# A change to a kernel

A Trainium2 kernel in raw Bass. Each change is traced through the code before it is run; then its result is given, and at the end why.

## The inputs

From the reference program:

~~~python
D_MODEL = 1024
BATCH = 1
SEQ = 512
DEPTH = 1
N_MEM = 256
CONV_CH = D_MODEL
CONV_WIDTH = 31
N_HEADS = 8
HEAD_DIM = D_MODEL // N_HEADS
ATTN_W = N_HEADS * HEAD_DIM
IDX_HEADS = 8
IDX_DIM = 64
TOPK_MAX = 256
Q_BLOCK = 128
X_HEADS = 4
X_HEAD_DIM = 128
X_W = X_HEADS * X_HEAD_DIM
D_FF = 4 * D_MODEL
EPS = 1e-6
IN_SIZES = (CONV_CH, CONV_CH, ATTN_W, ATTN_W, ATTN_W, IDX_HEADS * IDX_DIM, IDX_DIM, IDX_HEADS, D_MODEL, D_MODEL)
IN_WIDTH = sum(IN_SIZES)
ML_HEADS = 4
ML_QK = 64
ML_V = 128
ML_CONV = 4
ML_CHUNK = 64
MLA_HEADS = 8
MLA_NOPE = 64
MLA_ROPE = 32
MLA_V = 64
MLA_Q_RANK = 256
MLA_KV_RANK = 128
ROPE_THETA = 10000.0
D_FF_2 = 4 * D_MODEL
ML_WIDTH = ML_HEADS * ML_V
MLA_WIDTH = MLA_HEADS * MLA_V
MIX_WIDTH = ML_WIDTH + MLA_WIDTH
QK_COLS = 2 * ML_HEADS * ML_QK
GATE_COLS = 2 * ML_HEADS
IN_WIDTH_2 = QK_COLS + 2 * ML_WIDTH + GATE_COLS + MLA_Q_RANK + MLA_KV_RANK + MLA_ROPE
_drawn_inputs = setup_inputs
def setup_inputs(seed=0):
    out = dict(first_inputs(seed))
    for name, value in second_inputs(seed + 1).items():
        if name != "x":
            out[name + "_2"] = value
    return out
def setup_inputs(seed=0):
    import zlib
    import numpy as np
    out = dict(_drawn_inputs(seed))
    spreads = {}
    factors = {'norm_mix_g': 3.359,
     'b_gate': 8.0,
     'conv_ln_g': 5.128,
     'conv_ln_b': 5.342,
     'norm_x_g': 8.0,
     'norm_mem_g': 8.0,
     'conv_b_2': 15.195,
     'q_norm_2': 7.379,
     'kv_norm_2': 2.695,
     'norm_ffn_g': 4.187,
     'ml_head_norm_2': 7.511}
    for name, (base, spread) in spreads.items():
        noise = np.random.default_rng([zlib.crc32(name.encode()), seed]).standard_normal(out[name].shape)
        drawn = base * np.exp(spread * noise) if base else spread * noise
        out[name] = jnp.asarray(drawn.astype(out[name].dtype))
    for name, factor in factors.items():
        out[name] = (out[name] * factor).astype(out[name].dtype)
    return out
~~~

## The kernel

This version passes the check below. Parts that the changes do not touch are left out, as marked.

~~~python
from contextlib import ExitStack
import numpy as np
import concourse.bass as bass
from concourse import mybir
ALU = mybir.AluOpType
ACT = mybir.ActivationFunctionType
AX = mybir.AxisListType
F32 = mybir.dt.float32
F32R = mybir.dt.float32r
I32 = mybir.dt.int32
P = 128
D = 1024
KB = D // P
T = 512
# ... lines 15 to 20 left out
HEADS = 8
IDX_HEADS = 8
IDX_DIM = 64
TOPK = 128
XH = 4
ML_HEADS = 4
ML_QK = 64
ML_V = 128
ML_TAPS = 4
MLA_HEADS = 8
NOPE = 64
ROPE = 32
MLA_V = 64
FF_GROUPS = 4
RING = 4
# ... lines 36 to 51 left out
O = {}
_n = 0
for _name, _count in OUTS:
    O[_name] = _n
    _n += _count
DVE_FROM = O["CO"]
# ... lines 58 to 68 left out
CONSTS = [("ident", P), ("ones", P), ("bias", T), ("maskT", P), ("misc", 8)]
# ... lines 70 to 77 left out
PI_SAFE = float(np.nextafter(np.float32(np.pi), np.float32(0)))
PI_HI = 6.28125
PI_MID = float(np.float32(np.floor((TWO_PI - PI_HI) * 2.0 ** 21) / 2.0 ** 21))
PI_LO = float(np.float32(TWO_PI - PI_HI - PI_MID))
# ... lines 82 to 101 stand in the diff
            return ctx.enter_context(nc.semaphore(name))
        def at(name, shape, offset, dt=F32):
            return nc.alloc_sbuf_tensor_at(name, shape, dt, offset=offset)
        W0, A0, B0, C0 = 2048, 34816, 67584, 101376
# ... lines 106 to 109 left out
        a_hi = at("a_hi", [P, KB, T], A0, F32R)
        a_lo = at("a_lo", [P, KB, T], A0 + 16384, F32R)
        b_hi = at("b_hi", [P, KB, T], B0, F32R)
        b_lo = at("b_lo", [P, KB, T], B0 + 17408, F32R)
# ... lines 114 to 116 left out
        conv_io = at("conv_io", [P, KB, T], B0 + 17408)
# ... lines 118 to 123 left out
        rstd = at("rstd", [P, T], QK0)
        ssq = at("ssq", [P, T], QK0 + 2048)
        sq = at("sq", [P, 2, T], QK0 + 4096)
# ... lines 127 to 155 left out
        ln_rstd = at("ln_rstd", [P, T], small0 + 480)
        ln_sq = at("ln_sq", [P, KB, T], B0)
# ... lines 158 to 175 left out
        kh = at("kh", [P, MLA_HEADS, T], C0)
# ... lines 177 to 180 left out
        krT = at("krT", [P, T], B0 + 26624)
# ... lines 182 to 192 left out
        ffy = at("ffy", [P, KB, T], C0 + 16384)
# ... lines 194 to 199 left out
        ones = con("ones", P)
        eps = con("misc", 1, EPS_COL)
        ps = [ctx.enter_context(nc.psum_tensor(f"bank{i}", [P, 512], F32)) for i in range(8)]
        STAT = 4
# ... lines 204 to 207 left out
        evac_act = sem("evac_act")
        evac_dve = sem("evac_dve")
# ... lines 210 to 214 left out
        sems = {n: sem(n) for n in SEMAPHORES.split()}
# ... lines 216 to 218 left out
        DSA_G, X_G, MLA_G = 0, HEADS, HEADS + XH
# ... lines 220 to 252 left out
                sp.wait_ge(sems["y_written"], i + 1)
# ... lines 254 to 257 left out
            nc.gpsimd.memset(conv_in[:, :, 0:PAD], 0.0).then_inc(sems["pad_zeroed"], 1)
# ... lines 259 to 264 left out
        def _(pe):
            def mm(o, l, r, start=True, stop=True):
                return nc.tensor.matmul(o, l, r, start=start, stop=stop)
# ... lines 268 to 276 left out
            def chunk(c, slot, o, bank, hi, lo, width=T, ready=None, base=0, first=None, ks=range(KB)):
                if ks[0] == 0:
                    pe.wait_ge(w_lo_done, c + 1)
                    if o is not None:
                        bank_free(o, first)
                for k in ks:
                    if ready is not None:
                        pe.wait_ge(ready, base + k + 1)
                    m = three(ps[bank][:, 0:width], w_slot(w_hi, slot, k), w_slot(w_lo, slot, k),
                              hi[:, k, 0:width], lo[:, k, 0:width], k == 0, k == KB - 1)
                if ks[-1] == KB - 1:
                    m.then_inc(chunk_done, 1)
            def stage(name, n, hi, lo, width=T, ready=None, base=0):
                c0, o0 = CH[name], O[name]
# ... lines 291 to 317 left out
            def stat(n, bank, parts, width=T):
                for k, (s, v, part) in enumerate(parts):
                    if s is not None:
                        pe.wait_ge(s, v)
                    m = mm(ps[bank][:, 0:width], ones, part, k == 0, k == len(parts) - 1)
                m.then_inc(sems["stat_ready"], 1)
            def attend(G0, n_heads, score, value, hook=None):
                n_units = 4 * n_heads
                def scores(n):
                    U, G, qb = 4 * G0 + n, G0 + n // 4, n % 4
                    if U >= 2:
                        pe.wait_ge(sems["p_ready"], U - 1)
                    score(G, qb, ps[4 + U % 2][:, 0:keys_of(G, qb)]).then_inc(sems["s_ready"], 1)
                def turn(n):
                    U, G, qb = 4 * G0 + n, G0 + n // 4, n % 4
                    pe.wait_ge(sems["p_scaled"], U + 1)
                    if U >= 2:
                        pe.wait_ge(sems["pT_copied"], U - 1)
# ... lines 336 to 338 left out
                    m.then_inc(sems["pT_ready"], 1)
                def values_out(n):
                    U, G, qb = 4 * G0 + n, G0 + n // 4, n % 4
                    pe.wait_ge(sems["pT_copied"], U + 1)
# ... lines 343 to 348 left out
                    m.then_inc(sems["pv_done"], 1)
# ... lines 350 to 373 left out
            m.then_inc(sems["wi_turned"], 1)
            for n in range(3 * IDX_HEADS):
                qb, h = 1 + n // IDX_HEADS, n % IDX_HEADS
# ... lines 377 to 380 left out
                   kiT[r, 0:(qb + 1) * P]).then_inc(sems["logits_ready"], 1)
# ... lines 382 to 385 left out
            def qk_chunk(n, ks=range(KB)):
# ... lines 387 to 389 left out
                chunk(c, c % RING, None, n % 2, a_hi, a_lo, ks=ks)
            def conv_out_chunk(j, ks=range(KB)):
                c = CH["CO"] + j
                if ks[0] == 0 and j < 2:
                    pe.wait_ge(evac_act, DVE_FROM)
                elif ks[0] == 0:
                    pe.wait_ge(evac_dve, j - 1)
                chunk(c, c % RING, None, j % 2, b_hi, b_lo, ready=sems["convact_ready"] if j == 0 else None, ks=ks)
            def dsa_score(G, qb, o):
                pe.wait_ge(evac_act, O["ATT"] + 2 * G + 2)
                return mm(o, qT[:, G % 2, qb * P:(qb + 1) * P], kT[:, G % 2, 0:(qb + 1) * P])
            def dsa_hook(n):
                filler, ks = (n - 2) // 2, range(4 * (n % 2), 4 * (n % 2) + 4)
                if 0 <= filler < 2 * (HEADS - 2):
# ... lines 404 to 420 stand in the diff
                conv_out_chunk(j)
            pe.wait_ge(sems["ln_root"], 1)
            pe.wait_ge(evac_dve, KB)
            stage("AO", KB, c_hi, c_lo, ready=sems["o_ready"])
            stage("MX", KB, a_hi, a_lo, ready=sems["mix_ready"])
            def xq_chunk(h, ks=range(KB)):
                if ks[0] == 0:
                    last = O["QX"] + (h - RING if h < XH - 1 else 0)
                    pe.wait_ge(evac_dve, last + 1 - DVE_FROM)
                chunk(CH["QX"] + h, (CH["QX"] + h) % RING, None, (3, 0, 1, 3)[h], b_hi, b_lo,
                      ready=sems["hg_ready"] if h == 0 else None, ks=ks)
# ... lines 432 to 436 left out
            stat(2, STAT, [(sems["ssq_added"], KB, ssq[:, :])])
            xq_chunk(1, range(4))
            def x_score(G, qb, o):
                h = G - X_G
                pe.wait_ge(evac_dve, O["QX"] + h + 1 - DVE_FROM)
# ... lines 442 to 445 left out
            for j in range(XH):
                c = CH["OX"] + j
                pe.wait_ge(w_lo_done, c + 1)
                for r in range(2):
# ... lines 450 to 454 left out
                        m = three(ps[o % RING][:, :], w_slot(w_hi, c % RING, r * XH + k),
                                  w_slot(w_lo, c % RING, r * XH + k), xo_hi[:, k, :], xo_lo[:, k, :],
                                  k == 0, k == XH - 1)
# ... lines 458 to 476 stand in the diff
            stage("CKV", 1, a_hi, a_lo)
            stage("KR", 1, a_hi, a_lo)
            pe.wait_ge(sems["rt_done"], 1)
            for tb in range(TB):
                m = nc.tensor.transpose(ps[6][:, tb * P:(tb + 1) * P], ssq[:, tb * P:(tb + 1) * P], ident)
            m.then_inc(sems["rt_turned"], 1)
            stage("QK", 4, a_hi, a_lo)
            stat(6, STAT, [(sems["cq_squared"], k + 1, cq_sq[:, k, :]) for k in range(2)])
            stat(7, 5, [(sems["cq_squared"], 3, cq_sq[:, 2, :])])
            token_major(CH["VM"], O["VM"], TB, a_hi, a_lo)
            stage("OM", 4, a_hi, a_lo)
# ... lines 488 to 508 left out
            m.then_inc(sems["kv_keys_done"], 1)
# ... lines 510 to 516 left out
            pe.wait_ge(sems["gates_done"], 1)
# ... lines 518 to 521 left out
            m.then_inc(sems["gates_turned"], 1)
            pe.wait_ge(evac_dve, O["WO"] - DVE_FROM)
            pe.wait_ge(sems["gcols_done"], 1)
            pe.wait_ge(sems["rstd_ready"], 8)
            pe.wait_ge(sems["late_landed"], 32)
            pe.wait_ge(sems["qk_silu"], 4)
            num, dn, shared = ps[0], ps[1], ps[3]
            def ml_step(h, st):
# ... lines 530 to 545 left out
                if 4 <= st < 4 + TB:
# ... lines 547 to 553 left out
                    mm(num[:, jb * P:T], v_ml[:, jb, h * ML_V:(h + 1) * ML_V], part, jb == 0, jb == TB - 1)
                    mm(dn[:, jb * P:T], ones, part, jb == 0, jb == TB - 1).then_inc(sems["ml_out"], 1)
                if st == 10:
                    pe.wait_ge(sems["ml_sq"], h + 1)
                    mm(dn[:, :], ones, ml_square[:, :]).then_inc(sems["ml_sum"], 1)
            def ml_hook(n):
                for h in range(ML_HEADS):
# ... lines 561 to 568 stand in the diff
            attend(MLA_G, MLA_HEADS, mla_score,
                   lambda G, kb: v_mla[:, kb, (G - MLA_G) * MLA_V:(G - MLA_G + 1) * MLA_V], ml_hook)
            for n in range(4 * MLA_HEADS, ML_END):
                ml_hook(n)
            for j in range(KB):
                c, o = CH["WO"] + j, O["WO"] + j
                pe.wait_ge(w_lo_done, c + 1)
                if j == 0:
                    pe.wait_ge(sems["o_ready"], MLA_G + MLA_HEADS)
                bank_free(o)
                order = [k for k in range(KB) if k != ML_HEADS - 1] + [ML_HEADS - 1]
                for k in order:
                    if j == 0 and k < ML_HEADS:
                        pe.wait_ge(sems["ml_ready"], k + 1)
                    m = three(ps[o % RING][:, :], w_slot(w_hi, c % RING, k), w_slot(w_lo, c % RING, k),
# ... lines 584 to 594 stand in the diff
            rounded = [0]
            def round_chunk(c, slot, turn):
                act.wait_ge(raw_landed[slot], 16 * turn)
                if not isinstance(c, int) or c >= RING:
                    act.wait_ge(chunk_done, c - (RING - 1))
                A.copy(w_hi[:, slot, :], w_raw[:, slot, :]).then_inc(w_hi_done, 1)
            def round_to(c):
                while rounded[0] <= min(c + AHEAD, CHUNKS - 1):
# ... lines 603 to 610 stand in the diff
                A.copy(dst, ps[o % RING][rows, 0:width]).then_inc(evac_act, 1)
            def attend(G0, n_heads, hook=None, after=None):
                n_units = 4 * n_heads
                def exps(n):
                    U, G, qb = 4 * G0 + n, G0 + n // 4, n % 4
                    act.wait_ge(sems["s_masked"], U + 1)
                    if U >= 2:
                        act.wait_ge(sems["pT_ready"], U - 1)
                    r = slice(0, keys_of(G, qb))
                    A.activation(probs[:, U % 2, r], ps[4 + U % 2][:, r], ACT.Exp, bias=negmax[:, U % 2:U % 2 + 1],
                                 scale=-1.0, accum_out=rowsum[:, U % 2:U % 2 + 1]).then_inc(sems["p_ready"], 1)
                def turned(n):
                    U, G, qb = 4 * G0 + n, G0 + n // 4, n % 4
                    act.wait_ge(sems["pT_ready"], U + 1)
                    if U >= 2:
                        act.wait_ge(sems["pv_done"], U - 1)
                    r = slice(0, keys_of(G, qb))
                    A.copy(probsT[:, U % 2, r], ps[6 + U % 2][:, r]).then_inc(sems["pT_copied"], 1)
                def out_hi(G):
                    o, hi, _ = out_of(G)
                    act.wait_ge(sems["pv_done"], 4 * (G + 1))
# ... lines 632 to 679 left out
            for n in range(3 * IDX_HEADS):
                qb = 1 + n // IDX_HEADS
                act.wait_ge(sems["logits_ready"], n + 1)
                if n >= 2:
                    act.wait_ge(sems["score_added"], n - 1)
                A.activation(relu[:, n % 2, 0:(qb + 1) * P], ps[6 + n % 2][:, 0:(qb + 1) * P], ACT.Relu,
                             scale=float(IDX_DIM) ** -0.5).then_inc(sems["relu_ready"], 1)
            for j in range(16):
# ... lines 688 to 692 left out
                else:
                    A.copy(conv_in[:, j // 2, PAD:PAD + T], ps[o % RING][:, :]).then_inc(evac_act, 1)
# ... lines 695 to 705 left out
            def empty_qk(n):
# ... lines 707 to 709 left out
                dst = (qT if n % 2 == 0 else kT)[:, (n // 2) % 2, :]
                A.copy(dst, ps[n % 2][:, :]).then_inc(evac_act, 1)
            def dsa_hook(n):
                filler = (n - 2) // 2
                if n % 2 == 0 and filler >= 0:
# ... lines 715 to 735 stand in the diff
            act.wait_ge(sems["pv_done"], 4 * X_G)
            act.dma_start(res[:, :, :], xT).then_inc(x_again, 16)
            for j in range(CO_BESIDE, KB):
                round_to(CH["CO"] + j)
            for j in range(KB):
                round_to(CH["AO"] + j)
                act.wait_ge(sems["mix_added"], j + 1)
                A.copy(a_hi[:, j, :], gate_c[:, j, :]).then_inc(sems["mix_hi"], 1)
            def residual(e, hset, i, gain, dst_hi, done, src=None, gain_g=None):
                src = res if src is None else src
# ... lines 746 to 753 stand in the diff
                        act.wait_ge(sems["ssqg_added"], i)
                    A.activation(sq_g[:, :], src[:, i, :], ACT.Square, scale=gain_g).then_inc(sems["res_sqg"], 1)
            for j in range(KB):
                round_to(CH["MX"] + j)
                residual(0, 0, j, col("norm_x_g", j), b_hi, (evac_dve, O["MX"] + j + 1 - DVE_FROM))
            round_to(CH["QX"])
            root(2, rstd[:, :], STAT, 1.0 / D)
# ... lines 761 to 769 left out
            def ff_group(name, s, g, last=None, beside=None):
                c0, o0 = CH[name], O[name]
# ... lines 772 to 785 left out
                                act.wait_ge(sems["f_ready"], f - 1)
# ... lines 787 to 791 left out
            def feed_forward(name, s, last, beside=None):
                ff_group(name, s, 0, beside=beside)
                with act.Fori(1, FF_GROUPS - 1) as g:
                    ff_group(name, s, g)
                rounded[0] = CH[name] + 16 * (FF_GROUPS - 1) + AHEAD
                ff_group(name, s, FF_GROUPS - 1, last)
            act.wait_ge(sems["pv_done"], 4 * MLA_G)
            act.dma_start(posi[NOPE:NOPE + ROPE, :], pos_in.to_broadcast([ROPE, T])).then_inc(sems["late_landed"], 16)
            act.dma_start(sel[0:ML_HEADS, :], sel_in).then_inc(sems["late_landed"], 16)
            rr = slice(NOPE, NOPE + ROPE)
# ... lines 802 to 812 left out
            act.wait_ge(sems["mean2"], 1)
# ... lines 814 to 822 left out
                         ).then_inc(sems["gate_step"], 1)
            A.copy(gt[g4, 1, :], krT[32:32 + ML_HEADS, :]).then_inc(sems["gate_step"], 1)
            act.wait_ge(sems["gate_step"], 2)
            A.activation(gt[g4, 2, :], gt[g4, 1, :], ACT.Abs, bias=col("b_gates_2", 1, p1=ML_HEADS)
                         ).then_inc(sems["gate_step"], 1)
            act.wait_ge(sems["gate_step"], 3)
            A.activation(gt[g4, 2, :], gt[g4, 2, :], ACT.Exp, scale=-1.0).then_inc(sems["gate_step"], 1)
            act.wait_ge(sems["gate_step"], 4)
            A.activation(gt[g4, 2, :], gt[g4, 2, :], ACT.Ln, bias=con("misc", 1, ONE_COL, p1=ML_HEADS)
                         ).then_inc(sems["gate_step"], 1)
            A.copy(rot[NOPE:NOPE + ROPE, 1, :], krT[96:128, :]).then_inc(sems["kr_moved"], 1)
# ... lines 834 to 837 left out
            for i in range(3):
                act.wait_ge(sems["cn_scaled"], i + 1)
                A.copy(cn_hi[:, i, :], cq[:, i, :]).then_inc(sems["cn_hi_done"], 1)
# ... lines 841 to 844 left out
            for j in range(4):
                round_to(CH["OM"] + j)
                act.wait_ge(evac_dve, O["OM"] + j + 1 - DVE_FROM)
                A.activation(ogate[:, j, :], ogate[:, j, :], ACT.Sigmoid).then_inc(sems["o_gated"], 1)
            for h in range(MLA_HEADS):
                c, o = CH["UQ"] + h // 4, O["UQ"] + h
                round_to(c)
                act.wait_ge(chunk_done, c + 1)
                A.copy(qh[0:NOPE, h, :], ps[o % RING][0:NOPE, :])
                if h >= 2:
# ... lines 855 to 860 stand in the diff
                    act.wait_ge(sems["ml_rows"], 2 * h + 1)
                    if h >= 1:
                        act.wait_ge(sems["ml_diag"], TB * h)
                    A.copy(mrow[:, :], ps[3][:, :]).then_inc(sems["ml_mrow"], 1)
                if st == 1:
# ... lines 866 to 868 left out
                    A.activation(floor_[:, :], ps[3][:, :], ACT.Exp, scale=-1.0).then_inc(sems["ml_fl"], 1)
# ... lines 870 to 893 left out
                if st == 12:
                    act.wait_ge(sems["ml_gated"], h + 1)
                    A.copy(a_hi[:, h, :], hml[:, h % 2, :]).then_inc(sems["ml_hi"], 1)
# ... lines 897 to 901 left out
            attend(MLA_G, MLA_HEADS, after=ml_hook)
            for n in range(4 * MLA_HEADS, ML_END):
                ml_hook(n)
            for j in range(KB):
                round_to(CH["WO"] + j)
                residual(3, None, j, None, None, (evac_dve, O["WO"] + j + 1 - DVE_FROM), src=mixed)
# ... lines 908 to 914 stand in the diff
        @block.vector
        def _(dve):
            V = nc.vector
            def inverse(n, t):
                dve.wait_ge(sems["stat_root"], n + 1)
                V.reciprocal(t, t).then_inc(sems["rstd_ready"], 1)
                dve.wait_ge(sems["rstd_ready"], n + 1)
            def out_lo(G):
                o, hi, lo = out_of(G)
                dve.wait_ge(sems["o_hi"], G + 1)
                V.tensor_tensor(lo, o, hi.bitcast(F32), ALU.subtract).then_inc(sems["o_ready"], 1)
            def attend(G0, n_heads, hook=None):
                n_units = 4 * n_heads
                def mask(n):
                    U, G, qb = 4 * G0 + n, G0 + n // 4, n % 4
                    b = U % 2
                    dve.wait_ge(sems["s_ready"], U + 1)
                    if U >= 2:
                        dve.wait_ge(sems["p_ready"], U - 1)
# ... lines 934 to 937 left out
                def normalise(n):
                    U, G, qb = 4 * G0 + n, G0 + n // 4, n % 4
                    b = U % 2
                    dve.wait_ge(sems["p_ready"], U + 1)
                    p = probs[:, b, 0:keys_of(G, qb)]
                    V.reciprocal(rowinv[:, b:b + 1], rowsum[:, b:b + 1]).then_inc(sems["p_inv"], 1)
                    dve.wait_ge(sems["p_inv"], U + 1)
                    V.tensor_scalar(p, p, rowinv[:, b:b + 1], None, ALU.mult).then_inc(sems["p_scaled"], 1)
# ... lines 946 to 958 left out
                            ).then_inc(sems["gains_ready"], 1)
# ... lines 960 to 969 left out
            dve.wait_ge(sems["wi_turned"], 1)
# ... lines 971 to 973 left out
            for n in range(3 * IDX_HEADS):
                qb, h = 1 + n // IDX_HEADS, n % IDX_HEADS
# ... lines 976 to 1004 left out
            dve.wait_ge(sems["pad_zeroed"], 1)
            with dve.Fori(0, KB // 2) as r:
                def blk(t, e, a, b):
                    return t[:, bass.ds(2 * r + e, 1), a:b].rearrange("p o n -> p (o n)")
                for e in range(2):
                    dve.wait_ge(evac_act, 4 * r + (O["C"] + 2 * e + 2))
                    u = blk(conv_in, e, PAD, PAD + T)
                    V.tensor_tensor(u, u, blk(conv_io, e, 0, T), ALU.mult).then_inc(sems["gated"], 1)
                for k in range(TAPS):
                    for e in range(2):
# ... lines 1015 to 1017 left out
                        if k == 0:
                            dve.wait_ge(sems["gated"], 2 * r + (e + 1))
                            V.tensor_scalar(acc, u, w, cols[:, bass.ds(2 * r + (COL["conv_b"] + e), 1)],
                                            ALU.mult, ALU.add).then_inc(sems["tap_done"], 1)
# ... lines 1022 to 1024 left out
                        V.scalar_tensor_tensor(out=blk(conv_io, e, 0, T) if last else acc, in0=u, scalar=w,
                                               in1=acc, op0=ALU.mult, op1=ALU.add
                                               ).then_inc(sems["conv_done"] if last else sems["tap_done"], 1)
            def gate_conv(j):
                dve.wait_ge(chunk_done, CH["CO"] + j + 1)
                V.tensor_tensor(gate_c[:, j, :], ps[j % 2][:, :], gate_c[:, j, :], ALU.mult).then_inc(evac_dve, 1)
            def dsa_hook(n):
# ... lines 1032 to 1056 stand in the diff
            for j in range(KB):
                dve.wait_ge(chunk_done, CH["AO"] + j + 1)
                V.tensor_tensor(gate_a[:, j, :], ps[(O["AO"] + j) % RING][:, :], gate_a[:, j, :], ALU.mult
                                ).then_inc(evac_dve, 1)
                dve.wait_ge(evac_dve, O["AO"] + j + 1 - DVE_FROM)
                V.tensor_tensor(gate_c[:, j, :], gate_c[:, j, :], gate_a[:, j, :], ALU.add).then_inc(sems["mix_added"], 1)
                dve.wait_ge(sems["mix_hi"], j + 1)
# ... lines 1064 to 1071 stand in the diff
                    dve.wait_ge(sems["ssq_added"], n)
                    V.tensor_tensor(ssq[:, :], ssq[:, :], sq[:, i % 2, :], ALU.add).then_inc(sems["ssq_added"], 1)
            def split_residual(hset, i, gain, hi, lo):
                dve.wait_ge(sems["hg_hi"], KB * (min(hset, 3)) + i + 1)
                V.scalar_tensor_tensor(out=lo[:, i, :], in0=res[:, i, :], scalar=gain,
                                       in1=hi[:, i, :].bitcast(F32), op0=ALU.mult, op1=ALU.subtract
                                       ).then_inc(sems["hg_ready"], 1)
            def accumulate(o, t, i, own=True):
                if own:
                    dve.wait_ge(evac_dve, o - DVE_FROM)
                V.tensor_tensor(t[:, i, :], ps_of(o), t[:, i, :], ALU.add).then_inc(evac_dve, 1)
            def ps_of(o):
                return ps[o % RING][:, :]
# ... lines 1085 to 1108 left out
            def ff_group(name, s, g, dst, last=None, beside=None):
                c0, o0 = CH[name], O[name]
                for j in range(2 * KB):
                    if beside is not None:
                        beside(j)
                    dve.wait_ge(chunk_done, g * 16 + (c0 + j + 1))
                    o = g * 16 + (o0 + j)
                    bank = ps[(o0 + j) % RING][:, :]
                    if j < KB:
                        f = g * KB + (32 * s + j)
                        if not isinstance(f, int) or f >= 2:
                            if not (s == 0 and j < 2 and not isinstance(f, int)):
                                dve.wait_ge(sems["f_sq"], f - 1)
                        V.scalar_tensor_tensor(out=ff_t[:, j % 2, :], in0=bank, scalar=0.0, in1=rstd[:, :],
                                               op0=ALU.max, op1=ALU.mult).then_inc(evac_dve, 1)
                        dve.wait_ge(sems["f_hi"], f + 1)
                        V.tensor_tensor(b_lo[:, j, :], ff_f[:, j % 2, :], b_hi[:, j, :].bitcast(F32), ALU.subtract
# ... lines 1126 to 1133 stand in the diff
                ff_group(name, s, 0, dst, beside=beside)
                with dve.Fori(1, FF_GROUPS - 1) as g:
                    ff_group(name, s, g, dst)
                ff_group(name, s, FF_GROUPS - 1, dst, last)
            def last_ff1(i):
                split_residual(2, i, g2g[:, i:i + 1], a_hi, a_lo)
                add_square(2, i)
# ... lines 1141 to 1143 left out
                else:
                    dve.wait_ge(sems["ssqg_added"], i)
                    V.tensor_tensor(ssq_g[:, :], ssq_g[:, :], sq_g[:, :], ALU.add).then_inc(sems["ssqg_added"], 1)
            rr = slice(NOPE, NOPE + ROPE)
# ... lines 1148 to 1152 left out
            def rotary(j):
                if j == KB:
                    dve.wait_ge(sems["late_landed"], 32)
                    stepwise(V.tensor_copy(ang, posi[rr, :]), 1)
                    stepwise(V.tensor_scalar(ang, ang, con("misc", 1, INV_COL, NOPE, NOPE + ROPE), None, ALU.mult), 2)
                if KB < j < KB + 3:
                    dst, turn_off, off = ((sinT, 0.0, 0.0), (cosT, 0.25, float(np.pi / 2)))[j - KB - 1]
# ... lines 1160 to 1173 left out
            dve.wait_ge(sems["gains_ready"], 1)
# ... lines 1175 to 1179 left out
            dve.wait_ge(sems["stat_ready"], 6)
            V.scalar_tensor_tensor(out=sq[:, 0, :], in0=ps[5][:, :], scalar=1.0 / D, in1=sq[:, 0, :],
                                   op0=ALU.mult, op1=ALU.mult).then_inc(sems["mean2"], 1)
# ... lines 1183 to 1194 left out
            V.memset(qk_in[:, :, 0:ML_TAPS - 1], 0.0).then_inc(sems["qk_pad"], 1)
            dve.wait_ge(sems["qk_pad"], 1)
# ... lines 1197 to 1223 left out
            dve.wait_ge(sems["gate_step"], 5)
# ... lines 1225 to 1230 left out
            V.tensor_tensor(gt[g4, 3, :], gt[g4, 3, :], gt[g4, 4, :], ALU.add).then_inc(sems["gates_done"], 1)
# ... lines 1232 to 1236 left out
            for b in range(TB):
                dve.wait_ge(chunk_done, CH["VM"] + 4)
                V.tensor_scalar(v_ml[:, b, :], ps_of(O["VM"] + b), rtcol[:, b:b + 1], None, ALU.mult
                                ).then_inc(evac_dve, 1)
            dve.wait_ge(sems["kr_moved"], 1)
            dve.wait_ge(sems["rope_step"], 15)
            chained(V.tensor_tensor(rot[rr, 0, :], krT[rr, :], cosT, ALU.mult), 7)
            chained(V.tensor_tensor(rot[rr, 1, :], rot[rr, 1, :], sinT, ALU.mult), 8)
            chained(V.tensor_tensor(krT[rr, :], rot[rr, 0, :], rot[rr, 1, :], ALU.add), 9)
            for j in range(4):
                dve.wait_ge(chunk_done, CH["OM"] + j + 1)
                V.tensor_tensor(ogate[:, j, :], ps_of(O["OM"] + j), rt[:, :], ALU.mult).then_inc(evac_dve, 1)
            for h in range(MLA_HEADS):
                bank = ps_of(O["UQ"] + h)
                dve.wait_ge(sems["q_moved"], h + 1)
                V.tensor_tensor(qh[rr, h, :], bank[rr, :], cosT, ALU.mult).then_inc(evac_dve, 1)
                V.tensor_tensor(rot[rr, h % 2, :], rot[rr, h % 2, :], sinT, ALU.mult).then_inc(sems["rope_half"], 1)
                dve.wait_ge(evac_dve, O["UQ"] + h + 1 - DVE_FROM)
                dve.wait_ge(sems["rope_half"], h + 1)
# ... lines 1256 to 1270 stand in the diff
            def ml_step(h, st):
                hm = hml[:, h % 2, :]
                if st == 1:
# ... lines 1274 to 1276 left out
                    for b in range(TB):
                        V.scalar_tensor_tensor(out=negm_diag[:, b, :], in0=mrow[:, b * P:(b + 1) * P], scalar=-1.0,
                                               in1=con("maskT", P), op0=ALU.mult, op1=ALU.add
# ... lines 1280 to 1308 left out
                if st == 13:
                    dve.wait_ge(sems["ml_hi"], h + 1)
                    V.tensor_tensor(a_lo[:, h, :], hm, a_hi[:, h, :].bitcast(F32), ALU.subtract
                                    ).then_inc(sems["ml_ready"], 1)
# ... lines 1313 to 1318 stand in the diff
            for n in range(-ML_LEAD, 0):
                ml_hook(n)
            attend(MLA_G, MLA_HEADS, ml_hook)
            for n in range(4 * MLA_HEADS, ML_END):
                ml_hook(n)
            for j in range(KB):
# ... lines 1325 to 1331 stand in the diff
                                       in1=rstd[:, :], op0=ALU.mult, op1=ALU.mult).then_inc(sems["post_scaled"], 1)
                dve.wait_ge(sems["post_scaled"], j + 1)
# ... lines 1334 to 1344 stand in the diff
                V.scalar_tensor_tensor(out=ffy[:, j, :], in0=ffy[:, j, :], scalar=col("norm_post_mlp_2", j),
                                       in1=rstd[:, :], op0=ALU.mult, op1=ALU.mult).then_inc(sems["y_scaled"], 1)
                dve.wait_ge(sems["y_scaled"], j + 1)
                V.tensor_tensor(y_out[:, j, :], ffy[:, j, :], res[:, j, :], ALU.add).then_inc(sems["y_written"], 1)
# ... lines 1349 to 1353 left out
def _stream(i):
    w1, w2 = i["w_in"][0], i["w_in_2"][0]
    kv, chunks = i["wx_kv"][0], []
    def blocks(w, n, c0=0):
# ... lines 1358 to 1387 left out
    def feed_forward(up, down):
        for g in range(FF_GROUPS):
            blocks(up, KB, D * g)
            blocks(down[D * g:D * (g + 1)], KB)
    feed_forward(i["w_ff1"][0], i["w_ff2"][0])
    o0 = 2 * ML_HEADS * ML_QK
# ... lines 1394 to 1479 left out
~~~

## The check

Each version is built for the chip and then run in the instruction-level simulator with its race detector on. The run must end, and the outputs must be finite and agree with the reference within bounds. A version can fail by a data race, a semaphore race, a deadlock, NaN or inf, wrong values, a read of memory that it has not written, or a refusal by the build. The simulator fills memory that was never written with NaN and refuses most reads of bytes that still belong to an earlier tile.

## Change 1, to the kernel above

~~~diff
--- before.py
+++ after.py
@@ -82,20 +82,20 @@
 ROUND = 12582912.0
 SEMAPHORES = """
 angles centred cn_hi_done cn_ready cn_scaled conv_done convact_ready cq_squared f_hi f_ready f_sq
-gains_ready gate_step gated gates_done gates_turned gcols_done hg_hi hg_ready kr_moved kv_keys_done
-late_landed ln_hi ln_inv ln_root ln_scaled ln_silu ln_squared ln_sum logits_ready mean2 mix_added
+gains_ready gate_step gated gates_done gates_turned gcols_done hg_hi hg_ready kr_moved kv_keys_done kv_odd
+late_landed ln_added ln_hi ln_inv ln_root ln_scaled ln_silu ln_squared ln_sum logits_ready mean2 mix_added
 mix_hi mix_ready ml_abs ml_conv ml_decay ml_diag ml_fl ml_floor ml_gated ml_hi ml_inv ml_normed
 ml_num ml_out ml_ready ml_mrow ml_root ml_rows ml_s ml_sT ml_sq ml_sum norm2 o_gated o_hi o_ready ox_first
-pT_copied pT_ready p_inv p_ready p_scaled pad_zeroed post_added post_scaled pv_done q_moved qk_pad
+pT_copied pT_ready p_inv p_ready p_scaled pad_zeroed post_added post_scaled post_summed pv_done q_moved qk_pad
 qk_silu relu_ready res_sq res_sqg rope_done rope_half rope_q rope_step row_step rstd_ready rt_cols rt_done
 rt_turned s_masked s_negmax s_ready score_added score_masked sines squares ssq_added ssqg_added
 start_hi start_ready start_scaled stat_ready stat_root tap_done topk_done topk_step wi_copied
-wi_turned x2_done y_scaled y_written y_zeroed
+wi_turned x2_done y_scaled y_written
 """
 CO_BESIDE = 3
 ML_EVERY, ML_LEAD = 7, 2
 ML_END = ML_EVERY * (ML_HEADS - 1) - ML_LEAD + 14
-LN_SQ_AT, LN_VAR_AT, LN_SILU_AT = 5, 10, 17
+LN_MEAN_AT, LN_VAR_AT, LN_SILU_AT, LN_SPLIT_AT = 4, 9, 14, 15
 def program(nc, stream, xT, memT, cols_in, consts_in, sel_in, pos_in, out):
     with ExitStack() as ctx:
         def sem(name):
@@ -404,17 +404,12 @@
                     qk_chunk(4 + filler, ks)
                 elif filler >= 0:
                     conv_out_chunk(filler - 2 * (HEADS - 2), ks)
-                if n == LN_VAR_AT:
-                    for k in range(KB):
-                        pe.wait_ge(sems["ln_squared"], k + 1)
-                        m = mm(ps[3][:, :], ones, ln_sq[:, k, :], k == 0, k == KB - 1)
-                    m.then_inc(sems["ln_sum"], 1)
+                if n in (LN_MEAN_AT, LN_VAR_AT):
+                    pe.wait_ge(sems["ln_added"], (KB - 1) * (1 if n == LN_MEAN_AT else 2))
+                    mm(ps[3][:, :], ones, ln_rstd[:, :]).then_inc(sems["ln_sum"], 1)
             for n in range(4):
                 qk_chunk(n)
-            for k in range(KB):
-                pe.wait_ge(sems["conv_done"], k + 1)
-                m = mm(ps[3][:, :], ones, conv_io[:, k, :], k == 0, k == KB - 1)
-            m.then_inc(sems["ln_sum"], 1)
+            pe.wait_ge(sems["conv_done"], KB)
             attend(DSA_G, HEADS, dsa_score,
                    lambda G, kb: values[:, kb, G * P:(G + 1) * P], dsa_hook)
             for j in range(CO_BESIDE, KB):
@@ -458,19 +453,24 @@
                     if r == 0:
                         m.then_inc(sems["ox_first"], 1)
                 m.then_inc(chunk_done, 1)
-            def feed_forward(name, s, hset):
+            def feed_forward(name, s, hset, norm):
                 c0, o0 = CH[name], O[name]
-                with pe.Fori(0, FF_GROUPS) as g:
-                    for j in range(KB):
-                        chunk(g * 16 + (c0 + j), (c0 + j) % RING, g * 16 + (o0 + j), (o0 + j) % RING,
-                              a_hi, a_lo, T, sems["hg_ready"] if j == 0 else None, KB * hset, first=o0 + j)
-                    for j in range(KB, 2 * KB):
-                        chunk(g * 16 + (c0 + j), (c0 + j) % RING, g * 16 + (o0 + j), (o0 + j) % RING,
-                              b_hi, b_lo, T, sems["f_ready"] if j == KB else None, g * KB + 32 * s,
-                              first=o0 + j)
-            pe.wait_ge(sems["pv_done"], 4 * MLA_G)
-            stat(3, STAT, [(sems["ssq_added"], 2 * KB, ssq[:, :])])
-            feed_forward("FF1", 0, 1)
+                def ff_chunk(g, j, ready=None, base=0, ks=range(KB)):
+                    hi, lo = (a_hi, a_lo) if j < KB else (b_hi, b_lo)
+                    chunk(g * 16 + (c0 + j), (c0 + j) % RING, g * 16 + (o0 + j), (o0 + j) % RING, hi, lo, T,
+                          ready, base, first=o0 + j, ks=ks)
+                for k in range(KB):
+                    ff_chunk(0, 0, sems["hg_ready"], KB * hset, range(k, k + 1))
+                    norm(k)
+                for j in range(1, 2 * KB):
+                    ff_chunk(0, j, sems["f_ready"] if j == KB else None, 32 * s)
+                with pe.Fori(1, FF_GROUPS) as g:
+                    for j in range(2 * KB):
+                        ff_chunk(g, j, sems["f_ready"] if j == KB else None, g * KB + 32 * s)
+            def norm_ffn(k):
+                if k == KB - 1:
+                    stat(3, STAT, [(sems["ssq_added"], 2 * KB, ssq[:, :])])
+            feed_forward("FF1", 0, 1, norm_ffn)
             stage("CQ", 2, a_hi, a_lo, ready=sems["hg_ready"], base=2 * KB)
             stat(4, STAT, [(sems["ssq_added"], 3 * KB, ssq[:, :])])
             stat(5, 5, [(sems["ssqg_added"], KB, ssq_g[:, :])])
@@ -561,8 +561,8 @@
                     ml_step(h, n + ML_LEAD - ML_EVERY * h)
             def mla_score(G, qb, o):
                 h = G - MLA_G
-                if h == 0 and qb == 0:
-                    pe.wait_ge(sems["rope_done"], MLA_HEADS)
+                if qb == 0:
+                    pe.wait_ge(sems["rope_done"], h + 1)
                 return mm(o, qh[0:NOPE + ROPE, h, qb * P:(qb + 1) * P], kh[0:NOPE + ROPE, h, 0:(qb + 1) * P])
             for n in range(-ML_LEAD, 0):
                 ml_hook(n)
@@ -584,11 +584,12 @@
                               a_hi[:, k, :], a_lo[:, k, :], k == order[0], k == order[-1])
                 m.then_inc(chunk_done, 1)
             stat(8, STAT, [(sems["ssq_added"], 4 * KB, ssq[:, :])])
-            pe.wait_ge(sems["rstd_ready"], 9)
+            def norm_pre_mlp(k):
+                pe.wait_ge(sems["res_sq"], 4 * KB + k + 1)
+                mm(ps[STAT][:, :], ones, sq[:, k % 2, :], k == 0, k == KB - 1).then_inc(sems["post_summed"], 1)
+            feed_forward("FF2", 1, 3, norm_pre_mlp)
+            pe.wait_ge(sems["rstd_ready"], 10)
             stat(9, STAT, [(sems["ssq_added"], 5 * KB, ssq[:, :])])
-            feed_forward("FF2", 1, 3)
-            pe.wait_ge(sems["rstd_ready"], 10)
-            stat(10, STAT, [(sems["ssq_added"], 6 * KB, ssq[:, :])])
         @block.scalar
         def _(act):
             A = nc.scalar
@@ -603,8 +604,11 @@
                     n = rounded[0]
                     round_chunk(n, n % RING, n // RING + 1)
                     rounded[0] += 1
-            def root(n, dst, bank, scale, width=T, bias_ap=None):
-                act.wait_ge(sems["stat_ready"], n + 1)
+            def root(n, dst, bank, scale, width=T, sums=None):
+                if sums is None:
+                    act.wait_ge(sems["stat_ready"], n + 1 if n < 9 else n)
+                else:
+                    act.wait_ge(*sums)
                 A.activation(dst, ps[bank][:, 0:width], ACT.Sqrt, bias=eps, scale=scale).then_inc(sems["stat_root"], 1)
             def empty(c, o, dst, rows=slice(0, P), width=T):
                 act.wait_ge(chunk_done, c + 1)
@@ -715,21 +719,23 @@
                     round_to(CH["ATT"] + 4 + filler)
                 if n % 2 == 1 and 0 <= filler < 2 * (HEADS - 2):
                     empty_qk(4 + filler)
-                if n == LN_SQ_AT:
-                    for k in range(KB):
+                if LN_MEAN_AT < n <= LN_MEAN_AT + KB // 2:
+                    for k in range(2 * (n - LN_MEAN_AT) - 2, 2 * (n - LN_MEAN_AT)):
                         act.wait_ge(sems["centred"], k + 1)
                         A.activation(ln_sq[:, k, :], conv_io[:, k, :], ACT.Square).then_inc(sems["ln_squared"], 1)
-                if n == LN_VAR_AT:
+                if n == LN_VAR_AT + 1:
                     act.wait_ge(sems["ln_sum"], 2)
                     A.activation(ln_rstd[:, :], ps[3][:, :], ACT.Sqrt, bias=eps, scale=1.0 / D
                                  ).then_inc(sems["ln_root"], 1)
-                if n == LN_SILU_AT:
-                    for k in range(KB):
+                if n in (LN_SILU_AT, LN_SILU_AT + 4):
+                    for k in range(n - LN_SILU_AT, n - LN_SILU_AT + 4):
                         act.wait_ge(sems["ln_scaled"], k + 1)
                         A.activation(conv_io[:, k, :], conv_io[:, k, :], ACT.Silu, bias=col("conv_ln_b", k)
                                      ).then_inc(sems["ln_silu"], 1)
-                        act.wait_ge(sems["ln_silu"], k + 1)
-                        A.copy(b_hi[:, k, :], conv_io[:, k, :]).then_inc(sems["ln_hi"], 1)
+                if 0 <= n - LN_SPLIT_AT < KB:
+                    k = n - LN_SPLIT_AT
+                    act.wait_ge(sems["ln_silu"], k + 1)
+                    A.copy(b_hi[:, k, :], conv_io[:, k, :]).then_inc(sems["ln_hi"], 1)
             for n in range(4):
                 empty_qk(n)
             attend(DSA_G, HEADS, dsa_hook)
@@ -746,8 +752,12 @@
                 act.wait_ge(*done)
                 if dst_hi is not None:
                     A.activation(dst_hi[:, i, :], src[:, i, :], ACT.Copy, scale=gain).then_inc(sems["hg_hi"], 1)
-                if KB * e + i >= 2:
-                    act.wait_ge(sems["ssq_added"], KB * e + i - 1)
+                if e == 4 and i >= 2:
+                    act.wait_ge(sems["post_summed"], i - 1)
+                elif e == 5 and i < 2:
+                    act.wait_ge(sems["post_summed"], KB - 1 + i)
+                elif KB * e + i >= 2:
+                    act.wait_ge(sems["ssq_added"], KB * (e if e < 5 else 4) + i - 1)
                 A.activation(sq[:, i % 2, :], src[:, i, :], ACT.Square).then_inc(sems["res_sq"], 1)
                 if gain_g is not None:
                     if i >= 1:
@@ -855,6 +865,10 @@
                     act.wait_ge(sems["rope_q"], h - 1)
                 A.copy(rot[rr, h % 2, :], ps[o % RING][96:128, :]).then_inc(sems["q_moved"], 1)
             round_to(CH["UKV"])
+            act.wait_ge(sems["kv_keys_done"], 1)
+            for j in range(4):
+                A.copy(kh[0:NOPE, 2 * j + 1, :], ps[(O["UKV"] + j) % RING][NOPE:2 * NOPE, :]
+                       ).then_inc(sems["kv_odd"], 1)
             round_to(CH["UKV"] + 1)
             def ml_step(h, st):
                 if st == 0:
@@ -908,7 +922,7 @@
             root(8, rstd[:, :], STAT, 1.0 / D)
             for j in range(KB):
                 residual(4, 3, j, col("norm_pre_mlp_2", j), a_hi, (sems["post_added"], j + 1))
-            root(9, rstd[:, :], STAT, 1.0 / D)
+            root(9, rstd[:, :], STAT, 1.0 / D, sums=(sems["post_summed"], KB))
             feed_forward("FF2", 1, lambda i, o: residual(
                 5, None, i, None, None, (evac_dve, o + 1 - DVE_FROM), src=ffy))
             root(10, rstd[:, :], STAT, 1.0 / D)
@@ -1032,25 +1046,40 @@
                 beside = (n - 2) // 2 - 2 * (HEADS - 2)
                 if n % 2 == 1 and beside >= 0:
                     gate_conv(beside)
-                if n == LN_SQ_AT:
+                if n < LN_MEAN_AT:
+                    for k in range(max(2 * n, 1), 2 * n + 2):
+                        if k >= 2:
+                            dve.wait_ge(sems["ln_added"], k - 1)
+                        dve.wait_ge(sems["conv_done"], KB)
+                        V.tensor_tensor(ln_rstd[:, :], conv_io[:, 0, :] if k == 1 else ln_rstd[:, :],
+                                        conv_io[:, k, :], ALU.add).then_inc(sems["ln_added"], 1)
+                if 0 <= n - LN_MEAN_AT < KB // 2:
                     dve.wait_ge(sems["ln_sum"], 1)
-                    for k in range(KB):
+                    for k in range(2 * (n - LN_MEAN_AT), 2 * (n - LN_MEAN_AT) + 2):
                         V.scalar_tensor_tensor(out=conv_io[:, k, :], in0=ps[3][:, :], scalar=-1.0 / D,
                                                in1=conv_io[:, k, :], op0=ALU.mult, op1=ALU.add
                                                ).then_inc(sems["centred"], 1)
+                if LN_MEAN_AT < n <= LN_MEAN_AT + KB // 2:
+                    for k in range(max(2 * (n - LN_MEAN_AT) - 2, 1), 2 * (n - LN_MEAN_AT)):
+                        dve.wait_ge(sems["ln_squared"], k + 1)
+                        if k >= 2:
+                            dve.wait_ge(sems["ln_added"], KB - 1 + k - 1)
+                        V.tensor_tensor(ln_rstd[:, :], ln_sq[:, 0, :] if k == 1 else ln_rstd[:, :],
+                                        ln_sq[:, k, :], ALU.add).then_inc(sems["ln_added"], 1)
                 if n == LN_VAR_AT + 1:
                     dve.wait_ge(sems["ln_root"], 1)
                     V.reciprocal(ln_rstd[:, :], ln_rstd[:, :]).then_inc(sems["ln_inv"], 1)
                     dve.wait_ge(sems["ln_inv"], 1)
-                    for k in range(KB):
+                if 0 <= n - LN_VAR_AT - 1 < KB // 2:
+                    for k in range(2 * (n - LN_VAR_AT - 1), 2 * (n - LN_VAR_AT)):
                         V.scalar_tensor_tensor(out=conv_io[:, k, :], in0=conv_io[:, k, :],
                                                scalar=col("conv_ln_g", k), in1=ln_rstd[:, :],
                                                op0=ALU.mult, op1=ALU.mult).then_inc(sems["ln_scaled"], 1)
-                if n == LN_SILU_AT + 1:
-                    for k in range(KB):
-                        dve.wait_ge(sems["ln_hi"], k + 1)
-                        V.tensor_tensor(b_lo[:, k, :], conv_io[:, k, :], b_hi[:, k, :].bitcast(F32), ALU.subtract
-                                        ).then_inc(sems["convact_ready"], 1)
+                if 0 <= n - LN_SPLIT_AT < KB:
+                    k = n - LN_SPLIT_AT
+                    dve.wait_ge(sems["ln_hi"], k + 1)
+                    V.tensor_tensor(b_lo[:, k, :], conv_io[:, k, :], b_hi[:, k, :].bitcast(F32), ALU.subtract
+                                    ).then_inc(sems["convact_ready"], 1)
             attend(DSA_G, HEADS, dsa_hook)
             for j in range(CO_BESIDE, KB):
                 gate_conv(j)
@@ -1064,8 +1093,8 @@
                 V.tensor_tensor(a_lo[:, j, :], gate_c[:, j, :], a_hi[:, j, :].bitcast(F32), ALU.subtract
                                 ).then_inc(sems["mix_ready"], 1)
             def add_square(e, i):
-                n = KB * e + i
-                dve.wait_ge(sems["res_sq"], n + 1)
+                n = KB * (e if e < 5 else 4) + i
+                dve.wait_ge(sems["res_sq"], KB * e + i + 1)
                 if i == 0:
                     V.tensor_copy(ssq[:, :], sq[:, 0, :]).then_inc(sems["ssq_added"], 1)
                 else:
@@ -1126,8 +1155,11 @@
                                         ).then_inc(sems["f_ready"], 1)
                     else:
                         i = j - KB
-                        dve.wait_ge(evac_dve, g * 16 + (o0 + j - DVE_FROM))
-                        V.tensor_tensor(dst[:, i, :], bank, dst[:, i, :], ALU.add).then_inc(evac_dve, 1)
+                        if s == 1 and isinstance(g, int) and g == 0:
+                            V.tensor_copy(dst[:, i, :], bank).then_inc(evac_dve, 1)
+                        else:
+                            dve.wait_ge(evac_dve, g * 16 + (o0 + j - DVE_FROM))
+                            V.tensor_tensor(dst[:, i, :], bank, dst[:, i, :], ALU.add).then_inc(evac_dve, 1)
                         if last is not None:
                             last(i)
             def feed_forward(name, s, dst, last, beside=None):
@@ -1256,15 +1288,13 @@
                 V.tensor_tensor(qh[rr, h, :], qh[rr, h, :], rot[rr, h % 2, :], ALU.add).then_inc(sems["rope_q"], 1)
             dve.wait_ge(sems["kv_keys_done"], 1)
             for j in range(4):
-                bank = ps_of(O["UKV"] + j)
-                V.tensor_copy(kh[0:NOPE, 2 * j, :], bank[0:NOPE, :])
-                V.tensor_copy(kh[0:NOPE, 2 * j + 1, :], bank[NOPE:2 * NOPE, :]).then_inc(evac_dve, 1)
+                dve.wait_ge(sems["kv_odd"], j + 1)
+                V.tensor_copy(kh[0:NOPE, 2 * j, :], ps_of(O["UKV"] + j)[0:NOPE, :]).then_inc(evac_dve, 1)
             dve.wait_ge(chunk_done, CH["UKV"] + 1)
             for j in range(TB):
                 V.tensor_copy(v_mla[:, j, :], ps_of(O["UKV"] + 4 + j)).then_inc(evac_dve, 1)
             dve.wait_ge(sems["rope_q"], MLA_HEADS)
-            for h in range(MLA_HEADS):
-                V.tensor_copy(kh[rr, h, :], krT[rr, :]).then_inc(sems["rope_done"], 1)
+            V.tensor_copy(kh[rr, 0, :], krT[rr, :]).then_inc(sems["rope_done"], 1)
             dve.wait_ge(sems["gates_turned"], 1)
             V.tensor_copy(gcols[:, :, :], ps[7][:, 0:TB * ML_HEADS].rearrange("p (t h) -> p t h", t=TB)
                           ).then_inc(sems["gcols_done"], 1)
@@ -1313,6 +1343,8 @@
             def ml_hook(n):
                 for h in range(ML_HEADS):
                     ml_step(h, n + ML_LEAD - ML_EVERY * h)
+                if n >= 0 and n % 4 == 0 and n // 4 + 1 < MLA_HEADS:
+                    V.tensor_copy(kh[rr, n // 4 + 1, :], krT[rr, :]).then_inc(sems["rope_done"], 1)
                 if 0 <= n < KB:
                     V.scalar_tensor_tensor(out=res[:, n, :], in0=res[:, n, :], scalar=col("norm_final_g", n),
                                            in1=rstd[:, :], op0=ALU.mult, op1=ALU.mult).then_inc(sems["x2_done"], 1)
@@ -1325,7 +1357,6 @@
                 dve.wait_ge(chunk_done, CH["WO"] + j + 1)
                 V.tensor_copy(mixed[:, j, :], ps_of(O["WO"] + j)).then_inc(evac_dve, 1)
                 add_square(3, j)
-            V.memset(ffy[:, :, :], 0.0).then_inc(sems["y_zeroed"], 1)
             inverse(8, rstd[:, :])
             for j in range(KB):
                 V.scalar_tensor_tensor(out=mixed[:, j, :], in0=mixed[:, j, :], scalar=col("norm_post_mix_2", j),
@@ -1334,11 +1365,8 @@
                 V.tensor_tensor(res[:, j, :], res[:, j, :], mixed[:, j, :], ALU.add).then_inc(sems["post_added"], 1)
                 if j >= 1:
                     split_residual(3, j - 1, col("norm_pre_mlp_2", j - 1), a_hi, a_lo)
-                    add_square(4, j - 1)
             split_residual(3, KB - 1, col("norm_pre_mlp_2", KB - 1), a_hi, a_lo)
-            add_square(4, KB - 1)
             inverse(9, rstd[:, :])
-            dve.wait_ge(sems["y_zeroed"], 1)
             feed_forward("FF2", 1, ffy, lambda i: add_square(5, i))
             inverse(10, rstd[:, :])
             for j in range(KB):
~~~

### Trace

1. Hunks in order.
- Semaphores: adds `kv_odd`, `ln_added`, `post_summed`; drops `y_zeroed`. LN steps move to 4, 9, 14, 15.
- PE `dsa_hook`: one `ones` matmul over `ln_rstd` into `ps[3]` at n=4 and n=9, replacing eight each.
- PE feed_forward: group 0 peeled, chunk 0 split by k with `norm(k)` between; `pv_done` wait dropped; stat 3 follows chunk 0.
- PE `mla_score`: waits `rope_done` per head.
- PE tail: stat 9 becomes eight matmuls on `sq` inside FF2 chunk 0; the final stat is renumbered.
- ACT: `root` counts, LN squares, silu and split spread over steps, residual waits for e=4 and e=5, odd `kh` copies.
- DVE: LN sums in `ln_rstd`, `add_square` count, FF2 group 0 copy, even `kh` copies, per-head rope copies, `ffy` memset removed.

2. LN first sum. `range(max(2 * n, 1), 2 * n + 2)` gives k=1 at n=0, 2-3 at n=1, 4-5 at n=2, 6-7 at n=3. Seven increments match PE's `(KB - 1) * 1`. k=1 reads `conv_io` 0 and 1 after `conv_done` 8, and k=2 waits `ln_added` 1. So no byte of `ln_rstd` is read before k=1 writes it. `ln_rstd` is now written from n=0, against n=10 before. What else lies at `small0 + 480` is in omitted lines.

3. LN second sum. Centring runs at n=4..7 in pairs; ACT squares k=0,1 at n=5 up to k=6,7 at n=8. DVE sums k=1 at n=5 after `ln_squared` 2, and k=2 at n=6 after `ln_added` 8, up to k=7 after 13, ending at 14. PE n=9 waits 14. Could k=1 overwrite `ln_rstd` while PE reads it for the mean? DVE already waited `ln_sum` 1 at n=4. Could PE's second write to `ps[3]` meet a centring read? Count 14 implies all squares, hence `centred` 8. Closed both ways.

4. LN tail. ACT's root at n=10 waits `ln_sum` 2, so PE's read of `ln_rstd` is over. DVE at n=10 waits `ln_root`, inverts, waits `ln_inv`, and scales pairs at n=10..13. ACT silus 0-3 at n=14 (scaled by n=11) and 4-7 at n=18 (scaled by n=13). Split k=0..7 runs at n=15..22; k=4 at n=19 follows silu at n=18. `b_hi` lies over `ln_sq` at B0, but silu follows the inverse, which follows every read of `ln_sq`. `b_lo` lies over `conv_io` at the same index and is updated in place after `ln_hi` k+1. PE's first CO chunk comes at n=26, after the last split at n=22.

5. Do the new same-step waits close a cycle? PE n=4 needs DVE n=3; DVE n=4 needs PE n=4; ACT n=5 needs DVE n=4; DVE n=5 needs ACT n=5; DVE n=10 needs ACT n=10, which needs PE n=9; DVE n=15 needs ACT n=15. The hook dependencies never rise in step and form no cycle. A cycle would need ACT, before its hook n, to wait for something that DVE does after its hook n. The attend loop orders are left out. The old code already let ACT's hook wait on DVE's at n=5, and both ACT (`empty_qk`) and DVE (`gate_conv`) on PE's same n. No printed line makes a cycle, yet the DVE-on-ACT direction stays a residual risk.

6. FF1. Chunk 0 waits `hg_ready` 9..16 by k, then stat 3 waits `ssq_added` 16. Does dropping the `pv_done` wait expose bank 4? PE turned unit 46 only after `p_scaled` 47, which follows the Exp that read bank 4. Chunk 0 uses one of banks 0-3, so no other accumulation group shares its bank. PE needs a rounded FF1 weight before root 3: `round_to` runs `AHEAD` chunks on, so a positive value suffices; the value and the OX rounding calls are omitted. Later groups lack the `hg_ready` wait, but group 0 has met it on the same queue. `f_ready` bases are 0 then 8g for FF1, and 32 then 8g+32 for FF2, as before.

7. FF2 norm. PE k waits `res_sq` 33+k, reads `sq[k % 2]` and increments `post_summed`. ACT e=4: i=0,1 wait `ssq_added` 31 and 32, which e=3 reaches; i=2 waits `post_summed` 1, i=7 waits 6. For e=5, i=0 waits 7 (k=6 read slot 0) and i=1 waits 8. i=2 waits `ssq_added` 33, the count after e=5's first add. `add_square(5, i)` waits `res_sq` 41+i and counts from 32; the final stat waits 40. All agree.

8. Bank 4 and counts. The first new matmul into bank 4 must follow root 8's read. `res_sq` 33 follows `post_added` 1, which follows inverse 8 and `stat_root` 9. Closed. Stat 8 raises `stat_ready` to 9, and the last stat to 10; `root(10)` waits 10 and `root(9)` waits `post_summed` 8. PE waits `rstd_ready` 10 before reusing bank 4.

9. Does the split chunk deadlock with ACT? PE k=0 waits `hg_ready` 25, which DVE gives after `post_added` 2 and `hg_hi` 25. ACT i=2 writes `hg_hi` 27 before it waits `post_summed` 1. `post_added` needs nothing from ACT after root 8. Root 9 overwrites `rstd` only after `res_sq` 40, hence after all post-mix scaling. No cycle.

10. `ffy` without memset. Group 0 of FF2 passes the Python ints s=1, g=0, so all eight blocks are written by `V.tensor_copy(dst[:, i, :], bank)` before group 1 reads them. The skipped `evac_dve` wait guarded the read of `dst`, which is gone. FF1 still accumulates into `res`.

11. `kh`. ACT copies PSUM partitions 64-127 to SBUF 0-63 after `kv_keys_done`; ScalarE may read PSUM. DVE reads the same bank only after `kv_odd` j+1. By the Trainium skill's PSUM page, two engines reading one bank and quadrant at once collide even when both only read, so this wait is needed, and it is there. DVE's `evac_dve` afterwards covers ACT's read for PE's reuse. Head 0's rope copy follows all four `kv_odd` waits, so odd heads are covered transitively.

12. Rope copies. Heads 1..7 are written at n=0,4,..,24, raising `rope_done` to 8; head h's first score, unit 4h, is issued at step 4h-2, two steps after its copy. PE's wait h+1 matches. `krT` must now survive to n=24. It occupies B0+26624 to B0+28672; what the mLSTM buffers occupy is in omitted lines, and no printed write touches it in that span (FF2's `b_lo` comes later).

13. Weighing. No count, bank or first read fails in the printed lines. Residual risks are `krT`'s longer life, `ln_rstd`'s earlier start and the attend loop order at n=5, 10 and 15. The riskiest visible new access is the pair of ACT and DVE reads of the UKV banks, closed by `dve.wait_ge(sems["kv_odd"], j + 1)`. The forecast is a pass.

Verdict before the run: it passes the check (chance of passing: 77 in 100).

### Result

The version passed the check.

## Why change 1 passed

A near version failed with a data race:

~~~text
PsumBankConflict: PSUM bank conflict (core 0): PE WRITE(bank4) and the earlier DVE READ(bank4) both use PSUM bank 4, partitions 0-31, and nothing orders them: the earlier instruction is DVE instruction #417 and engine PE is only synchronized with DVE instructions through #58.
[cut]
~~~

From that version to this one:

~~~diff
--- before.py
+++ after.py
@@ -410,4 +410,5 @@
             for n in range(4):
                 qk_chunk(n)
+            pe.wait_ge(sems["conv_done"], KB)
             attend(DSA_G, HEADS, dsa_score,
                    lambda G, kb: values[:, kb, G * P:(G + 1) * P], dsa_hook)
~~~

The old PE block before `attend(DSA_G, ...)` did two jobs. It summed `conv_io`, and its `pe.wait_ge(sems["conv_done"], k + 1)` put PE behind all eight convolution blocks on DVE. The change moves the adding to DVE and deletes those matmuls, but keeps the order with one line: `pe.wait_ge(sems["conv_done"], KB)`.

Nothing else printed does this for the first scores. In `scores`, the `p_ready` wait starts at `U >= 2`, so unit 0 writes `ps[4]` after only `dsa_score`'s `evac_act` wait. The new `ln_added` wait comes at hook step 4, when the early units are already issued.

The near version differs only by lacking that line. Its message has a PE write to bank 4 against the earlier DVE instruction #417, with PE synchronized only through #58. The PE instruction is not named; likely it is unit 0's score. The DVE reader is likely in the convolution loop on DVE, whose `acc` is set in left-out lines.

The deciding rule is in the message and on the Trainium skill's PSUM page: two engines on one bank and quadrant must be ordered, whatever the addresses. That page says overlapping accesses raise `PSUM_COLLISION` on the chip; an overlap here is not run.

The trace in hindsight. The forecast was right. Two printed reasons are false, though neither changes the outcome. Step 9 says `post_added` needs nothing from ACT after root 8, but before `post_added` 3 DVE's queue passes `split_residual(3, j - 1, ...)` at j=1, which waits `hg_hi` 25 from ACT. There is still no cycle, because ACT writes each block's `hg_hi` before that block's `post_summed` wait. Step 11 calls the `kv_odd` wait needed because two engines collide on one bank and quadrant, but ACT reads partitions 64-127 and DVE partitions 0-63, which are different quadrants and do not collide by that rule. The wait does put ACT's read before the `evac_dve` count that frees the bank. The decisive line was also missed: step 1 lists the PE hunk as matmuls "replacing eight each" and omits `pe.wait_ge(sems["conv_done"], KB)`, and no later step asks what else the deleted `conv_done` waits ordered. Steps 6 and 8 check bank 4 only for stat 3, the new FF2 sums and the last stat, and step 13 ranks the UKV banks first.

The recounts hold: `ln_added` 7 and 14, splits at n=15 to 22, first CO chunk at n=26, `res_sq` 33 to 40, `stat_ready` 10, `rope_done` 8.

Steps 5, 6 and 12 leaned on left-out lines: the attend loop order, `AHEAD`, and the buffers near `krT`. The pass settles those doubts, and step 2's doubt about `ln_rstd`'s early start, for the simulator.

To carry over. When a block of matmuls is removed from a queue, list every later access that its waits also ordered, such as the first unguarded write to a PSUM bank, and check that a kept wait still covers it.
